# A change to a kernel

A Trainium2 kernel in raw Bass. Each change is traced through the code before it is run; then its result is given, and at the end why.

## The inputs

From the reference program:

~~~python
D_MODEL = 1024
BATCH = 1
SEQ = 512
DEPTH = 2
GRID_W = 64
CTX_LEN = 256
HEAD_DIM = 64
FOURIER_GROUPS = 4
FOURIER_GROUP_DIM = 64
FOURIER_WIDTH = FOURIER_GROUPS * FOURIER_GROUP_DIM
RET_HEADS = 4
RET_DK = 64
RET_DV = 64
RET_QK_WIDTH = RET_HEADS * RET_DK
RET_WIDTH = RET_HEADS * RET_DV
RET_CHUNK = 128
ATT_HEADS = 8
ATT_KV_HEADS = 2
ATT_GROUP = ATT_HEADS // ATT_KV_HEADS
ATT_WIDTH = ATT_HEADS * HEAD_DIM
ATT_KV_WIDTH = ATT_KV_HEADS * HEAD_DIM
WINDOW = 128
ATT_BLOCK = 128
KEY_SPAN = ATT_BLOCK + 2 * WINDOW
D_MIX = FOURIER_WIDTH + RET_WIDTH + ATT_WIDTH
D_FF = 2816
N_MOD = 9
ROPE_BASE = 10000.0
ROPE_AXIS_PAIRS = HEAD_DIM // 4
NORM_EPS = 1e-6
NEG_INF = -1e30
IN_SIZES = (FOURIER_WIDTH, RET_QK_WIDTH, RET_QK_WIDTH, RET_WIDTH, RET_WIDTH, ATT_WIDTH, ATT_KV_WIDTH, ATT_KV_WIDTH)
IN_OFFSETS = tuple(int(o) for o in np.cumsum(IN_SIZES)[:-1])
D_IN = int(sum(IN_SIZES))
kernel_name = 'hybrid_fourier_retention_swa_macaron_dit'
def setup_inputs(seed: int = 0) -> dict:
    key = jax.random.key(seed)
    ks = jax.random.split(key, 16)
    nrm = jax.random.normal
    f32 = jnp.float32
    x = nrm(ks[0], (BATCH, SEQ, D_MODEL), f32)
    c = nrm(ks[1], (BATCH, D_MODEL), f32)
    ctx = nrm(ks[2], (BATCH, CTX_LEN, D_MODEL), f32)
    c_ctx = nrm(ks[3], (D_MODEL,), f32)
    norm_w = 1.0 + 0.05 * nrm(ks[4], (DEPTH, 3, D_MODEL), f32)
    w_ada = nrm(ks[5], (DEPTH, D_MODEL, N_MOD * D_MODEL), f32) * (0.5 * D_MODEL ** -0.5)
    b_ada = 0.02 * nrm(ks[6], (DEPTH, N_MOD * D_MODEL), f32)
    ffn_w_in = nrm(ks[7], (DEPTH, 2, D_MODEL, 2 * D_FF), f32) * (D_MODEL ** -0.5)
    ffn_w_out = nrm(ks[8], (DEPTH, 2, D_FF, D_MODEL), f32) * (D_FF ** -0.5)
    w_in = nrm(ks[9], (DEPTH, D_MODEL, D_IN), f32) * (D_MODEL ** -0.5)
    w_o = nrm(ks[10], (DEPTH, D_MIX, D_MODEL), f32) * (D_MIX ** -0.5)
    base_logit = jnp.asarray(np.log(2.0 ** (5.0 + np.arange(RET_HEADS)) - 1.0).astype(np.float32))
    ret_decay = base_logit[None, None, :] + 0.1 * nrm(ks[11], (DEPTH, 2, RET_HEADS), f32)
    ret_gn_w = 1.0 + 0.05 * nrm(ks[12], (DEPTH, RET_WIDTH), f32)
    attn_sink = 0.5 * nrm(ks[13], (DEPTH, ATT_HEADS), f32)
    final_norm_w = 1.0 + 0.05 * nrm(ks[14], (D_MODEL,), f32)
    return {'x': x, 'c': c, 'ctx': ctx, 'c_ctx': c_ctx, 'norm_w': norm_w, 'w_ada': w_ada, 'b_ada': b_ada,
            'ffn_w_in': ffn_w_in, 'ffn_w_out': ffn_w_out, 'w_in': w_in, 'w_o': w_o, 'ret_decay': ret_decay,
            'ret_gn_w': ret_gn_w, 'attn_sink': attn_sink, 'final_norm_w': final_norm_w}
def setup_inputs(seed=0):
    import zlib
    import numpy as np
    out = dict(_drawn_inputs(seed))
    spreads = {}
    factors = {'ret_gn_w': 8.0, 'attn_sink': 44.893}
    for name, (base, spread) in spreads.items():
        noise = np.random.default_rng([zlib.crc32(name.encode()), seed]).standard_normal(out[name].shape)
        drawn = base * np.exp(spread * noise) if base else spread * noise
        out[name] = jnp.asarray(drawn.astype(out[name].dtype))
    for name, factor in factors.items():
        out[name] = (out[name] * factor).astype(out[name].dtype)
    return out
~~~

## The kernel

This version passes the check below. Parts that the changes do not touch are left out, as marked.

~~~python
import numpy as np
import concourse.bass as bass
from concourse import mybir
from contextlib import ExitStack
P = 128
D = 1024
KD = D // P
SEQ = 512
CTX = 256
TOK = SEQ + CTX
DEPTH = 2
DFF = 2816
HALF = DFF // P // 2
NMOD = 9
MT = NMOD * KD
HD = 64
RH = 4
AH = 8
EPS = 1e-6
NEG = -1e30
U_D = 896
WIN_TILES = 16
F_T, RQ_T, RK_T, RV_T, RG_T, AQ_T, AK_T, AV_T = 0, 2, 4, 6, 8, 10, 14, 15
ROPE_TILES = [2, 3, 4, 5, 10, 11, 12, 13, 14]
# ... lines 25 to 31 stand in the diff
    dft = np.stack([np.cos(ang), np.sin(ang)])
    g = np.arange(HD, dtype=np.float64)
    ang = 2 * np.pi * ((g[:, None] * g[None]) % HD) / HD
# ... lines 35 to 43 left out
    dist = (np.arange(U_D)[None] - 384.0) - np.arange(P)[:, None]
# ... lines 45 to 54 left out
def transformer(nc, x, c, ctx_in, c_ctx, norm_w, w_ada, b_ada, ffn_w_in, ffn_w_out, w_in, w_o,
# ... lines 56 to 60 left out
    ds = bass.ds
    ctx = ExitStack()
    with ctx:
        def sem(name):
            return ctx.enter_context(nc.semaphore(name))
# ... lines 66 to 71 left out
        at = nc.sbuf_base - total
# ... lines 73 to 75 left out
        a0, x0, m0 = start["ahi"], start["xhi"], start["m"]
        def place(name, shape, dt, offset):
            return nc.alloc_sbuf_tensor_at(name, shape, dt, offset=offset)
        def sb(name, shape, dt=f32):
            return ctx.enter_context(nc.sbuf_tensor(name, shape, dt))
        h = place("h", [P, KD, TOK], f32, start["h"])
        xhi = place("xhi", [P, KD, TOK], f32r, start["xhi"])
        xlo = place("xlo", [P, KD, TOK], f32r, start["xlo"])
        ahi = place("ahi", [P, HALF, TOK], f32r, start["ahi"])
        alo = place("alo", [P, HALF, TOK], f32r, start["alo"])
        raw = place("raw", [P, 2, HALF, P], f32, start["raw"])
        whi = place("whi", [P, 2, HALF, P], f32r, start["whi"])
        wlo = place("wlo", [P, 2, HALF, P], f32r, start["wlo"])
        ada = place("ada", [P, 2, KD, P], f32, start["ada"])
        rstd = place("rstd", [P, TOK], f32, m0)
# ... lines 91 to 97 stand in the diff
        dft_sb = place("dft_sb", [P, 2, SEQ // P, SEQ], f32, t0)
        rope_sb = place("rope_sb", [P, 2, SEQ], f32, m0)
        swapped = place("swapped", [P, SEQ], f32, m0 + 2 * SEQ * 4)
        pq = place("pq", [P, TOK // P, 4 * P], f32, m0)
        strips = place("strips", [P, 2, U_D + 640], f32, t0)
        strip_b = place("strip_b", [P, 640], f32, t0 + 2 * (U_D + 640) * 4)
# ... lines 104 to 119 left out
        ones = sb("ones", [P, P])
        dist_sb = sb("dist_sb", [P, U_D])
        eps = sb("eps", [P, 1])
        bias = sb("bias", [P, DEPTH * MT])
        vecs = sb("vecs", [P, 76])
        cond = sb("cond", [P, KD, 2])
        mod = sb("mod", [P, DEPTH * MT, 2])
        acol = sb("acol", [P, KD, 2])
        gcol = sb("gcol", [P, KD, 2])
        sink = sb("sink", [P, DEPTH * AH])
        lg = sb("lg", [P, DEPTH * 2 * RH])
# ... lines 131 to 139 left out
        pg = [ctx.enter_context(nc.psum_tensor(f"pg{i}", [P, 1024], f32)) for i in range(2)]
        pn = ctx.enter_context(nc.psum_tensor("pn", [P, 1024], f32))
        p67 = ctx.enter_context(nc.psum_tensor("p67", [P, 1024], f32))
        pa = [p67[:, 0:512], p67[:, 512:1024]]
        s_raw = [sem(f"raw_loaded{s}") for s in range(2)]
        s_whi = [sem(f"whi_ready{s}") for s in range(2)]
        s_w = [sem(f"weights_ready{s}") for s in range(2)]
# ... lines 147 to 152 stand in the diff
        s_const = sem("consts_loaded")
        s_vec = sem("vectors_loaded")
        s_x = sem("x_loaded")
# ... lines 156 to 158 left out
        s_cond = sem("cond_ready")
        s_xT = sem("x_transposed")
        s_xTr = [sem(f"x_transposed_read{b}") for b in range(2)]
# ... lines 162 to 174 stand in the diff
        s_rope = [sem(f"rope_loaded{l}") for l in range(DEPTH)]
        s_dft = [sem(f"dft_loaded{l}") for l in range(DEPTH)]
        s_f1 = [sem(f"f1_done{l}") for l in range(DEPTH)]
# ... lines 178 to 211 left out
        phases = []
# ... lines 213 to 230 left out
        def read_value(i, j):
            return j + (pair0(i) + 2)
        def raw_value(i, j):
            kind = phases[i][0]
            if kind == "win":
                return 16 * (first[i][1] + sum(dmas(kind, a) for a in range(j + 1)))
            return j * (16 * dmas(kind, 0)) + 16 * (first[i][1] + dmas(kind, 0))
        def tokens(i):
            kind, l, m = phases[i][:3]
            return SEQ if l == DEPTH - 1 and (kind == "wo" or m == NS - 1) else TOK
        def h_value(m, k):
            if m == 0:
# ... lines 243 to 254 stand in the diff
            return [(n, t, s) for n in blocks for t in range(GROUP) for s in range(KV_HEADS)]
        def local_keys(n):
            if n >= SEQ // P:
# ... lines 258 to 264 left out
        def _(sp):
            for l in range(DEPTH):
                sp.dma_start(rows[0:MT, l, :], b_ada[l].rearrange("(r q) -> r q", q=P)).then_inc(s_rows, 16)
            sp.dma_start(rows[0:48, 2, :], norm_w.rearrange("l i (k q) -> (l i k) q", q=P)).then_inc(s_rows, 16)
            sp.dma_start(rows[48:56, 2, :], c.rearrange("b (k q) -> (b k) q", q=P)).then_inc(s_rows, 16)
            sp.dma_start(rows[56:64, 2, :], c_ctx.rearrange("(k q) -> k q", q=P)).then_inc(s_rows, 16)
            sp.dma_start(rows[64:68, 2, :], ret_gn_w.rearrange("l (k q) -> (l k) q", q=P)).then_inc(s_rows, 16)
            sp.dma_start(consts[:, :], small).then_inc(s_const, 16)
            for tt in range(TOK // P):
# ... lines 274 to 289 stand in the diff
                if phases[i][0] == "wo":
                    sp.dma_start(raw[:, s, 0:4], src[0]).then_inc(s_raw[s], 16)
                    for v in range(KV_HEADS):
                        sp.dma_start(raw[HD * v:HD * v + HD, s, 4:8], src[1 + v]).then_inc(s_raw[s], 16)
                else:
                    sp.dma_start(raw[:, s, 0:phases[i][5]], src).then_inc(s_raw[s], 16)
            def ffn_in_src(l, m, col):
                return ffn_w_in[l, m % 3 // 2][:, col].rearrange("(k p) n -> p k n", p=P)
            for i, (kind, l, m, hf, units, kt) in enumerate(phases):
# ... lines 299 to 340 stand in the diff
                                         ).then_inc(s_dft[l], 16)
                        if AQ_T <= n < AK_T:
                            sp.wait_ge(s_w[n % 2], j0 + n // 2)
                            for v in range(KV_HEADS):
                                c0 = AQ_COL + (v * GROUP + n - AQ_T) * HD
                                src = w_in[l][:, c0:c0 + HD].rearrange("(k p) n -> p k n", p=P)
                                sp.dma_start(raw[:, n % 2, 0:KD, v * HD:(v + 1) * HD], src
                                             ).then_inc(s_raw[n % 2], 16)
                        else:
                            c0 = n * P
                            src = w_in[l][:, c0:c0 + P].rearrange("(k p) n -> p k n", p=P)
                            load_unit(i, n % 2, n // 2, src, j0 + n // 2)
                else:
                    with sp.Fori(0, units // 2) as j:
                        for s in range(2):
                            cols = ds(j * (2 * P) + s * P, P)
# ... lines 357 to 369 left out
        def _(pool):
            nc.gpsimd.memset(eps[:, :], EPS).then_inc(s_ones, 1)
            nc.gpsimd.memset(ones[:, :], 1.0).then_inc(s_ones, 1)
        @blk.tensor
        def _(pe):
            def split_product(s, kt, i, hi, lo, t, before):
                parts = [(0, SEQ)] + ([(SEQ, TOK)] if t == TOK else [])
                last = None
                for k in range(kt):
                    if before is not None:
                        before(k)
                    for n, (w, v) in enumerate(((whi, hi), (whi, lo), (wlo, hi))):
                        for p0, p1 in parts:
                            last = nc.tensor.matmul(pg[s][:, p0:p1], w[:, s, k], v[:, k, p0:p1],
                                                    start=(k == 0 and n == 0), stop=(k == kt - 1 and n == 2))
                last.then_inc(s_unit[s], 1)
            def unit(i, s, j, hi, lo, t, before=None):
# ... lines 387 to 400 stand in the diff
                last = nc.tensor.transpose(pn[:, r * P:r * P + n], rows[0:n, r, :], ident[0:n, 0:n])
            last.then_inc(s_rowsT, 1)
            for tt in range(TOK // P):
                pe.wait_ge(s_x, 16 * (TOK // P))
                if tt >= 2:
                    pe.wait_ge(s_xTr[tt % 2], tt // 2)
                for k in range(KD):
                    last = nc.tensor.transpose(pg[tt % 2][:, k * P:(k + 1) * P], xtok[:, tt, k * P:(k + 1) * P],
# ... lines 409 to 425 stand in the diff
                for s in range(2):
                    pe.wait_ge(s_free[s], read_value(i, WIN_TILES // 2 - 1))
                pe.wait_ge(s_zr[l], len(ROPE_TILES))
                for tt in range(nt):
                    if tt >= 2:
                        pe.wait_ge(s_pq[l], tt - 1)
                    for ft in range(2):
                        last = nc.tensor.matmul(pa[tt % 2][:, ft * 256:ft * 256 + 256],
                                                z[:, F_T + ft, tt * P:(tt + 1) * P], cs64, start=True, stop=True)
                    last.then_inc(s_f1[l], 1)
                pe.wait_ge(s_pq[l], nt)
                pe.wait_ge(s_dft[l], 16)
                for ft in range(2):
                    dst = (pn, pg[0])[ft]
                    for tt in range(nt):
                        for cs in range(2):
                            w = pq[:, tt, ft * 256 + cs * P:ft * 256 + cs * P + P]
                            if tt < SEQ // P:
                                last = nc.tensor.matmul(dst[:, 0:SEQ], w, dft_sb[:, cs, tt],
# ... lines 445 to 543 left out
                def att_out(pr):
# ... lines 545 to 547 left out
                    nc.tensor.transpose(pa[1][:, 0:P], otok[:, pr % 2], ident).then_inc(s_oT[l], 1)
                att_scores(0)
                pe.wait_ge(s_var2[l], 1)
                for q in range(len(units) + 3):
# ... lines 552 to 557 left out
                    if q < len(units):
                        att_transpose(q)
            for i, (kind, l, m, hf, units, kt) in enumerate(phases):
                t = tokens(i)
# ... lines 562 to 583 stand in the diff
                    while n < WIN_TILES:
                        e = n
                        while e < WIN_TILES and win_tokens(l, e) == win_tokens(l, n):
                            e += 2
                        runs.append((n // 2, e // 2, win_tokens(l, n)))
# ... lines 589 to 595 stand in the diff
                    pe.wait_ge(s_y[l], y_count(l))
                    with pe.Fori(0, units // 2) as j:
                        unit(i, 0, j, xhi, xlo, t)
                        unit(i, 1, j, xhi, xlo, t)
            for s in range(2):
                pe.wait_ge(s_free[s], h_value(NS, KD - 2))
            for tt in range(SEQ // P):
                if tt >= 2:
                    pe.wait_ge(s_fo, tt - 1)
                for k in range(KD):
                    last = nc.tensor.transpose(pg[tt % 2][:, k * P:(k + 1) * P], h[:, k, tt * P:(tt + 1) * P], ident)
                last.then_inc(s_fT, 1)
        @blk.scalar
        def _(act):
# ... lines 610 to 614 left out
            def split_hi(i, s, j, after=None):
                act.wait_ge(s_raw[s], raw_value(i, j))
                if i or not isinstance(j, int) or j:
                    act.wait_ge(s_unit[s], j + pair0(i))
                nk = phases[i][5]
                nc.scalar.copy(whi[:, s, 0:nk], raw[:, s, 0:nk]).then_inc(s_whi[s], 1)
# ... lines 621 to 623 left out
            for tt in range(0, TOK // P, 2):
                act.wait_ge(s_xT, tt + 1)
                nc.scalar.copy(h[:, :, tt * P:(tt + 1) * P], pg[0][:, :].rearrange("p (k t) -> p k t", k=KD)
                               ).then_inc(s_xTr[0] if tt < 4 else s_free[0], 1)
            split_hi(0, 0, 0)
            split_hi(0, 1, 0)
# ... lines 630 to 659 stand in the diff
                for tt in range(nt):
                    act.wait_ge(s_f1[l], tt + 1)
                    length = SEQ if tt < SEQ // P else CTX
                    nc.scalar.mul(pq[:, tt], pa[tt % 2], float((length * HD) ** -0.5)).then_inc(s_pq[l], 1)
                for ft in range(2):
                    act.wait_ge(s_f2[l], ft + 1)
                    nc.scalar.copy(xhi[:, ft, 0:tq], (pn, pg[0])[ft][:, 0:tq]).then_inc(s_yhi[l], 1)
# ... lines 667 to 691 left out
                for q in range(len(units) + 4):
                    if q < len(units):
# ... lines 694 to 700 left out
                        nc.scalar.activation(esink[:, q % 2:q % 2 + 1], sink[:, hd:hd + 1], ACT.Exp,
                                             bias=negm[:, q % 2:q % 2 + 1])
                        nc.scalar.activation(prob[:, q % 2, 0:w], pg[q % 2][:, TOK - w:TOK], ACT.Exp,
                                             bias=negm[:, q % 2:q % 2 + 1], accum_out=den[:, q % 2:q % 2 + 1]
                                             ).then_inc(s_p[l], 1)
                    if 1 <= q <= len(units):
# ... lines 707 to 711 left out
                        nc.scalar.copy(probT[:, (q - 1) % 2, nb * P:(nk + 2) * P], pn[:, 512:512 + (nk + 2 - nb) * P]
                                       ).then_inc(s_ptc[l], 1)
                    if q >= 4 and q % 2 == 0:
                        pr = (q - 4) // 2
# ... lines 716 to 721 stand in the diff
                more = i + 1 < len(phases)
                if kind in ("in", "win") and hf == 0:
                    norm(m)
                if kind == "in":
                    def step(f, nxt, jn):
                        act.wait_ge(s_unit[0], f + (j0 + 1))
                        if hf or not isinstance(f, int) or f:
                            if isinstance(f, int) and f == 0:
                                act.wait_ge(s_a[m, 0], HALF)
                            else:
                                act.wait_ge(s_a[m, hf], f)
                        nc.scalar.activation(gate[:, 0:t], pg[0][:, 0:t], ACT.Silu).then_inc(s_free[0], 1)
                        split_hi(nxt, 0, jn)
                        split_hi(nxt, 1, jn)
                    step(0, i, 1)
                    with act.Fori(1, HALF - 1) as f:
# ... lines 738 to 749 stand in the diff
                        act.wait_ge(s_unit[s], j0 + n // 2 + 1)
                        if RG_T <= n < AQ_T:
                            nc.scalar.activation(z[:, n, 0:tw], pg[s][:, 0:tw], ACT.Silu).then_inc(s_free[s], 1)
                        else:
                            scaled = RK_T <= n < RV_T or AQ_T <= n < AK_T
                            nc.scalar.mul(z[:, n, 0:tw], pg[s][:, 0:tw], HD ** -0.5 if scaled else 1.0
                                          ).then_inc(s_free[s], 1)
                        nxt, jn = (i, n // 2 + 1) if n + 2 < WIN_TILES else (i + 1, 0)
# ... lines 758 to 768 left out
        def _(dve):
# ... lines 770 to 774 left out
            def split_lo(i, s, j):
                dve.wait_ge(s_whi[s], j + (pair0(i) + 1))
                nk = phases[i][5]
                nc.vector.tensor_sub(wlo[:, s, 0:nk], raw[:, s, 0:nk], whi[:, s, 0:nk].bitcast(f32)
                                     ).then_inc(s_w[s], 1)
# ... lines 780 to 790 left out
            dve.wait_ge(s_vec, 16 * 3)
            link(nc.vector.tensor_scalar(lgt[:, 1], lg[:, :], -1.0, None, ALU.mult))
            nc.vector.tensor_tensor(lgt[:, 0], lg[:, :], lgt[:, 1], ALU.max).then_inc(s_lgd, 1)
# ... lines 794 to 797 left out
            link(nc.vector.tensor_tensor(lgt[:, 0], lgt[:, 0], nlg[:, :], ALU.add))
            link(nc.vector.tensor_tensor(lgt[:, 2], lgt[:, 2], nlg[:, :], ALU.add))
            link(nc.vector.reciprocal(lgt[:, 0], lgt[:, 0]))
            link(nc.vector.tensor_tensor(lgt[:, 2], lgt[:, 2], lgt[:, 0], ALU.mult))
            link(nc.vector.tensor_tensor(lgt[:, 2], lgt[:, 2], lgt[:, 1], ALU.mult))
            link(nc.vector.scalar_tensor_tensor(lg[:, :], lg[:, :], 0.0, lgt[:, 2], ALU.min, ALU.subtract))
# ... lines 804 to 835 stand in the diff
            def add_branch(i, s, j, n):
                dve.wait_ge(s_unit[s], j + (pair0(i) + 1))
                t = tokens(i)
                col = slice(n, n + 1) if isinstance(n, int) else ds(n, 1)
                for v, (p0, p1) in enumerate([(0, SEQ)] + ([(SEQ, TOK)] if t == TOK else [])):
                    hv = h[:, col, p0:p1].rearrange("p o t -> p (o t)")
                    last = nc.vector.scalar_tensor_tensor(hv, pg[s][:, p0:p1], gcol[:, col, v:v + 1].rearrange(
                        "p o v -> p (o v)"), hv, ALU.mult, ALU.add)
                last.then_inc(s_free[s], 1)
            def y_low(l, k, src, p0, p1, hi_count):
                dve.wait_ge(s_yhi[l], hi_count)
                nc.vector.tensor_sub(xlo[:, k, p0:p1], src, xhi[:, k, p0:p1].bitcast(f32)).then_inc(s_y[l], 1)
            def mix(i, l):
# ... lines 849 to 908 left out
                for q in range(len(units) + 4):
# ... lines 910 to 918 left out
                    if 1 <= q <= len(units):
# ... lines 920 to 925 left out
                        nc.vector.tensor_copy(probT[:, (q - 1) % 2, 0:nb * P], pn[:, 0:nb * P]).then_inc(s_ptl[l], 1)
                        nc.vector.tensor_tensor(rden[:, b], den[:, b], esink[:, b], ALU.add).then_inc(s_den[l], 1)
                        dve.wait_ge(s_den[l], q)
                        link(nc.vector.reciprocal(rden[:, b], rden[:, b]))
                        if q % 2 == 0:
                            pr = q // 2 - 1
                            dve.wait_ge(s_av[l], q)
                            for s in range(2):
                                last = nc.vector.tensor_scalar(otok[:, pr % 2, s * HD:(s + 1) * HD],
                                                               pa[0][:, s * HD:(s + 1) * HD], rden[:, s:s + 1], None,
                                                               ALU.mult)
                            last.then_inc(s_o[l], 1)
                    if q >= 4 and q % 2 == 0:
# ... lines 939 to 945 stand in the diff
                more = i + 1 < len(phases)
                if kind in ("in", "win") and hf == 0:
                    coefficients(m)
                    norm(m)
                if kind == "in":
                    def step(f, nxt, jn):
                        split_lo(nxt, 0, jn)
                        dve.wait_ge(s_unit[1], f + (j0 + 1))
                        dve.wait_ge(s_free[0], read_value(i, f))
                        col = slice(f, f + 1) if isinstance(f, int) else ds(f, 1)
                        hi = ahi[:, col, 0:t].rearrange("p o t -> p (o t)")
                        lo = alo[:, col, 0:t].rearrange("p o t -> p (o t)")
                        nc.vector.tensor_tensor(gate[:, 0:t], gate[:, 0:t], pg[1][:, 0:t], ALU.mult
                                                ).then_inc(s_free[1], 1)
                        dve.wait_ge(s_free[1], read_value(i, f))
                        nc.vector.tensor_copy(hi, gate[:, 0:t]).then_inc(s_ahi[m, hf], 1)
# ... lines 962 to 986 stand in the diff
                        if n in ROPE_TILES:
                            dve.wait_ge(s_free[s], read_value(i, n // 2))
# ... lines 989 to 996 left out
                            nc.vector.tensor_tensor(zn, zn, swapped[:, :], ALU.add).then_inc(s_zr[l], 1)
                        nxt, jn = (i, n // 2 + 1) if n + 2 < WIN_TILES else (i + 1, 0)
# ... lines 999 to 1009 left out
def kernel(**inputs):
# ... lines 1011 to 1015 left out
    for name in INPUTS + list(tables):
        a = np.ascontiguousarray(inputs[name] if name in inputs else tables[name])
        arrays[f"in_{name}"] = a
        args.append(nc.dram_tensor(f"in_{name}", a.shape, mybir.dt.from_np(a.dtype), kind="ExternalInput").ap())
    shape = (1, SEQ, D)
    args.append(nc.dram_tensor("out_h", shape, mybir.dt.float32, kind="ExternalOutput").ap())
    transformer(nc, *args)
    return run_bass_kernel_spmd(nc, [arrays], core_ids=[0]).results[0]["out_h"]
~~~

## The check

Each version is built for the chip and then run in the instruction-level simulator with its race detector on. The run must end, and the outputs must be finite and agree with the reference within bounds. A version can fail by a data race, a semaphore race, a deadlock, NaN or inf, wrong values, a read of memory that it has not written, or a refusal by the build. The simulator fills memory that was never written with NaN and refuses most reads of bytes that still belong to an earlier tile.

## Change 1, to the kernel above

~~~diff
--- before.py
+++ after.py
@@ -25,7 +25,9 @@
 AQ_COL = 1280
 KV_HEADS = 2
 GROUP = AH // KV_HEADS
-ADA_GROUPS = [(0, 16), (16, 38), (38, 64), (64, 88), (88, 110), (110, 144)]
+ADA_FIRST = 16
+ADA_PAIRS = {(0, 0, 0): (16, 11, 1), (0, 0, 1): (40, 11, 1), (0, 1, 0): (64, 11, 1),
+             (1, 0, 0): (88, 11, 3), (1, 0, 1): (116, 11, 3)}
 def constants():
     a = np.arange(SEQ, dtype=np.float64)
     ang = 2 * np.pi * ((a[:, None] * a[None]) % SEQ) / SEQ
@@ -91,7 +93,8 @@
         tnorm = place("tnorm", [P, 2, TOK], f32, m0 + TOK * 4)
         xfull = place("xfull", [P, 2, TOK], f32, m0 + 3 * TOK * 4)
         gate = place("gate", [P, TOK], f32, m0 + TOK * 4)
-        xtok = place("xtok", [P, TOK // P, D], f32, a0)
+        xtok = place("xtok", [P, TOK // P, D], f32, start["alo"])
+        ada_first = place("ada_first", [P, KD, ADA_FIRST * P], f32, x0)
         rows = place("rows", [P, 3, P], f32, m0)
         t0 = a0 + WIN_TILES * TOK * 4
         z = place("z", [P, WIN_TILES, TOK], f32, a0)
@@ -147,6 +150,8 @@
         s_unit = [sem(f"unit_done{s}") for s in range(2)]
         s_free = [sem(f"psum_read{s}") for s in range(2)]
         s_ada = [sem(f"ada_loaded{s}") for s in range(2)]
+        s_ada0 = [sem(f"ada_first_loaded{q}") for q in range(4)]
+        s_ada_first = sem("ada_first_done")
         s_ada_used = sem("ada_used")
         s_mod = sem("mod_ready")
         s_rows = sem("rows_loaded")
@@ -162,13 +167,14 @@
         s_lg = sem("decay_exp")
         s_lgd = sem("decay_ready")
         NS = 3 * DEPTH
-        s_sq = [sem(f"squares{m}") for m in range(NS)]
-        s_squ = [sem(f"squares_used{m}") for m in range(NS)]
-        s_r = [sem(f"rstd_ready{m}") for m in range(NS)]
-        s_t = [sem(f"t_ready{m}") for m in range(NS)]
-        s_xf = [sem(f"xfull_ready{m}") for m in range(NS)]
-        s_xn = [sem(f"xn_ready{m}") for m in range(NS)]
-        s_coef = [sem(f"coef_ready{m}") for m in range(NS)]
+        s_sq = sem("squares")
+        s_acc = sem("squares_summed")
+        s_ss = sem("sum_squares")
+        s_r = sem("rstd_ready")
+        s_t = sem("t_ready")
+        s_xf = sem("xfull_ready")
+        s_xn = sem("xn_ready")
+        s_coef = sem("coef_ready")
         s_ahi = {(m, hf): sem(f"a_hi{m}_{hf}") for m in (0, 2, 3, 5) for hf in range(2)}
         s_a = {(m, hf): sem(f"a_ready{m}_{hf}") for m in (0, 2, 3, 5) for hf in range(2)}
         s_zr = [sem(f"z_roped{l}") for l in range(DEPTH)]
@@ -243,12 +249,28 @@
                 return 1
             i = max(i for i, ph in enumerate(phases) if ph[2] == m - 1)
             return read_value(i, k // 2)
+        def next_norm(i):
+            kind, l, m, hf = phases[i][:4]
+            return m + 1 if (kind == "wo" or (kind == "out" and hf)) and m + 1 < NS else None
         def norm_tokens(m):
             return SEQ if m == NS - 1 else TOK
         def win_tokens(l, n):
             return TOK if l < DEPTH - 1 or n in (4, 5, 6, 7, 14, 15) else SEQ
-        def ada_group(l, m, hf):
-            return {(0, 0, 0): 1, (0, 0, 1): 2, (0, 2, 0): 3, (1, 3, 0): 4, (1, 3, 1): 5}.get((l, m, hf))
+        def ada_runs(i, n):
+            kind, l, m, hf = phases[i][:4]
+            b, first_pairs, second_pairs = ADA_PAIRS.get((l, m % 3 // 2, hf), (0, 0, 0))
+            count = {"in": first_pairs, "out": second_pairs}.get(kind, 0)
+            if kind == "out":
+                b += 2 * first_pairs
+            runs, at = [], 0
+            while at < min(count, n):
+                layer = (b + 2 * at) // MT
+                end = min(count, n, ((layer + 1) * MT - b) // 2)
+                runs.append((at, end, b, layer))
+                at = end
+            if at < n:
+                runs.append((at, n, None, l))
+            return runs
         ret_blocks = TOK // P
         def att_units(l):
             blocks = range(TOK // P if l < DEPTH - 1 else SEQ // P)
@@ -274,16 +296,12 @@
                 src = x[0] if tt < SEQ // P else ctx_in[0]
                 r = tt * P - (0 if tt < SEQ // P else SEQ)
                 sp.dma_start(xtok[:, tt, :], src[r:r + P, :]).then_inc(s_x, 16)
-            def load_ada(t, i=None, layer=None):
-                layer = t // MT if layer is None else layer
-                if i is not None:
-                    sp.wait_ge(s_ada_used, i * 2 + (t - 1))
-                elif t >= 2:
-                    sp.wait_ge(s_ada_used, t - 1)
+            def load_ada(t, i, layer):
+                if not (isinstance(i, int) and t + 2 * i < ADA_FIRST + 2):
+                    sp.wait_ge(s_ada_used, i * 2 + (t - ADA_FIRST - 1))
                 c0 = (t - layer * MT) * P
-                cols = slice(c0, c0 + P) if i is None else ds(i * (2 * P) + c0, P)
-                sp.dma_start(ada[:, t % 2], w_ada[layer][:, cols].rearrange("(k p) n -> p k n", p=P)
-                             ).then_inc(s_ada[t % 2], 16)
+                sp.dma_start(ada[:, t % 2], w_ada[layer][:, ds(i * (2 * P) + c0, P)].rearrange(
+                    "(k p) n -> p k n", p=P)).then_inc(s_ada[t % 2], 16)
             def load_unit(i, s, j, src, wait):
                 if wait is not None:
                     sp.wait_ge(s_w[s], wait)
@@ -299,42 +317,45 @@
                 j0 = pair0(i)
                 if kind == "in":
                     c0 = hf * HALF * P
-                    g = ada_group(l, m, hf)
-                    load_unit(i, 0, 0, ffn_in_src(l, m, slice(c0, c0 + P)), j0 if j0 else None)
-                    load_unit(i, 1, 0, ffn_in_src(l, m, slice(DFF + c0, DFF + c0 + P)), j0 if j0 else None)
-                    if i == 0:
-                        sp.dma_start(dist_sb[:, :], dist).then_inc(s_vec, 16)
-                        sp.dma_start(sink[:, :], attn_sink.rearrange("l n -> (l n)").partition_broadcast(P)
-                                     ).then_inc(s_vec, 16)
-                        sp.dma_start(lg[:, :], ret_decay.rearrange("l d n -> (l d n)").partition_broadcast(P)
-                                     ).then_inc(s_vec, 16)
-                        for t in range(*ADA_GROUPS[0]):
-                            load_ada(t)
-                    if g is not None:
-                        b = ADA_GROUPS[g][0]
-                        load_ada(b)
-                        load_ada(b + 1)
-                    cut = (MT - b) // 2 if g is not None and b < MT < b + 2 * HALF else HALF
-                    for f0, f1, layer in [(1, cut, l)] + ([(cut, HALF, l + 1)] if cut < HALF else []):
-                        with sp.Fori(f0, f1) as f:
-                            load_unit(i, 0, f, ffn_in_src(l, m, ds(f * P + c0, P)), f + j0)
-                            load_unit(i, 1, f, ffn_in_src(l, m, ds(f * P + (DFF + c0), P)), f + j0)
-                            if g is not None:
-                                load_ada(b, f, layer)
-                                load_ada(b + 1, f, layer)
-                    if g is not None:
-                        for t in range(b + 2 * HALF, ADA_GROUPS[g][1]):
-                            load_ada(t)
+                    def load_step(f, b, layer):
+                        load_unit(i, 0, f, ffn_in_src(l, m, ds(f * P + c0, P)), f + j0)
+                        load_unit(i, 1, f, ffn_in_src(l, m, ds(f * P + (DFF + c0), P)),
+                                  f + j0)
+                        if b is not None:
+                            load_ada(b, f, layer)
+                            load_ada(b + 1, f, layer)
                 elif kind == "out":
                     r0 = hf * HALF * P
-                    with sp.Fori(0, units // 2) as j:
+                    def load_step(j, b, layer):
                         for s in range(2):
                             src = ffn_w_out[l, m % 3 // 2][r0:r0 + HALF * P, ds(j * (2 * P) + s * P, P)]
                             load_unit(i, s, j, src.rearrange("(k p) n -> p k n", p=P), j + j0)
+                        if b is not None:
+                            load_ada(b, j, layer)
+                            load_ada(b + 1, j, layer)
+                if kind in ("in", "out"):
+                    for a, e, b, layer in ada_runs(i, units // 2):
+                        if i == 0 and a == 0:
+                            load_unit(i, 0, 0, ffn_in_src(l, m, slice(0, P)), None)
+                            load_unit(i, 1, 0, ffn_in_src(l, m, slice(DFF, DFF + P)), None)
+                            for q in range(4):
+                                cols = slice(q * 4 * P, (q + 1) * 4 * P)
+                                sp.dma_start(ada_first[:, :, cols], w_ada[0][:, cols].rearrange(
+                                    "(k p) n -> p k n", p=P)).then_inc(s_ada0[q], 16)
+                            sp.dma_start(dist_sb[:, :], dist).then_inc(s_vec, 16)
+                            sp.dma_start(sink[:, :], attn_sink.rearrange("l n -> (l n)").partition_broadcast(P)
+                                         ).then_inc(s_vec, 16)
+                            sp.dma_start(lg[:, :], ret_decay.rearrange("l d n -> (l d n)").partition_broadcast(P)
+                                         ).then_inc(s_vec, 16)
+                            load_ada(b, 0, layer)
+                            load_ada(b + 1, 0, layer)
+                            a = 1
+                        with sp.Fori(a, e) as j:
+                            load_step(j, b, layer)
                 elif kind == "win":
                     for n in range(WIN_TILES):
                         if n == 2:
-                            sp.wait_ge(s_xn[m], KD)
+                            sp.wait_ge(s_xn, KD * m + KD)
                             sp.dma_start(rope_sb[:, :, :], rope.rearrange("a p t -> p a t")).then_inc(s_rope[l], 16)
                         if n == 4:
                             sp.dma_start(dft_sb[:, :, :, :], dft.rearrange("a (t p) q -> p a t q", p=P)
@@ -387,14 +408,14 @@
                 pe.wait_ge(s_w[s], j + (pair0(i) + 1))
                 pe.wait_ge(s_free[s], read_value(i, j - 1))
                 split_product(s, phases[i][5], i, hi, lo, t, before)
-            def ada_tile(g, t, i=None):
-                b = ADA_GROUPS[g][0]
-                pe.wait_ge(s_ada[t % 2], 16 * (t // 2 + 1) if i is None else i * 16 + 16 * (t // 2 + 1))
-                col = 2 * (t - b)
-                dst = pa[g % 2][:, col:col + 2] if i is None else p67[:, ds(i * 4 + (512 * (g % 2) + col), 2)]
-                for k in range(KD):
-                    last = nc.tensor.matmul(dst, ada[:, t % 2, k], cond[:, k], start=(k == 0), stop=(k == KD - 1))
-                last.then_inc(s_ada_used, 1)
+            def ada_pair(t, i):
+                pe.wait_ge(s_mod, i + t // 2)
+                for b in range(2):
+                    pe.wait_ge(s_ada[b], i * 16 + (16 * ((t - ADA_FIRST) // 2) + 16))
+                    for k in range(KD):
+                        last = nc.tensor.matmul(pa[0][:, 2 * b:2 * b + 2], ada[:, b, k], cond[:, k],
+                                                start=(k == 0), stop=(k == KD - 1))
+                    last.then_inc(s_ada_used, 1)
             pe.wait_ge(s_rows, 16 * 6)
             pe.wait_ge(s_const, 16)
             for r, n in enumerate((MT, MT, 68)):
@@ -409,17 +430,19 @@
                                                ident)
                 last.then_inc(s_xT, 1)
             pe.wait_ge(s_cond, 1)
-            for t in range(*ADA_GROUPS[0]):
-                ada_tile(0, t)
+            for t in range(ADA_FIRST):
+                pe.wait_ge(s_ada0[t // 4], 16)
+                for k in range(KD):
+                    last = nc.tensor.matmul(pa[1][:, 2 * t:2 * t + 2], ada_first[:, k, t * P:(t + 1) * P], cond[:, k],
+                                            start=(k == 0), stop=(k == KD - 1))
+            last.then_inc(s_ada_first, 1)
             pe.wait_ge(s_ones, 2)
             def norm(m):
                 t = norm_tokens(m)
-                for k in range(KD):
-                    pe.wait_ge(s_sq[m], k + 1)
-                    for p0, p1 in [(0, SEQ)] + ([(SEQ, TOK)] if t == TOK else []):
-                        last = nc.tensor.matmul(pn[:, p0:p1], ones[:, :], xfull[:, k % 2, p0:p1],
-                                                start=(k == 0), stop=(k == KD - 1))
-                    last.then_inc(s_squ[m], 1)
+                pe.wait_ge(s_acc, (KD + 2) * m + 2 + KD)
+                for p0, p1 in [(0, SEQ)] + ([(SEQ, TOK)] if t == TOK else []):
+                    last = nc.tensor.matmul(pn[:, p0:p1], ones[:, :], rstd[:, p0:p1], start=True, stop=True)
+                last.then_inc(s_ss, 1)
             def mix(i, l):
                 nt = TOK // P if l < DEPTH - 1 else SEQ // P
                 tq = nt * P
@@ -562,22 +585,19 @@
                 if kind == "in":
                     if hf == 0:
                         norm(m)
-                    g = ada_group(l, m, hf)
-                    if g is not None and g >= 2:
-                        pe.wait_ge(s_mod, g - 1)
-                    with pe.Fori(0, HALF) as f:
-                        unit(i, 0, f, xhi, xlo, t, lambda k: pe.wait_ge(s_xn[m], k + 1))
-                        unit(i, 1, f, xhi, xlo, t)
-                        if g is not None:
-                            for b in range(2):
-                                ada_tile(g, ADA_GROUPS[g][0] + b, f)
-                    if g is not None:
-                        for at in range(ADA_GROUPS[g][0] + 2 * HALF, ADA_GROUPS[g][1]):
-                            ada_tile(g, at)
+                    for a, e, b, _ in ada_runs(i, units // 2):
+                        with pe.Fori(a, e) as f:
+                            unit(i, 0, f, xhi, xlo, t, lambda k: pe.wait_ge(s_xn, KD * m + k + 1))
+                            unit(i, 1, f, xhi, xlo, t)
+                            if b is not None:
+                                ada_pair(b, f)
                 elif kind == "out":
-                    with pe.Fori(0, units // 2) as j:
-                        unit(i, 0, j, ahi, alo, t, lambda k: pe.wait_ge(s_a[m, hf], k + 1))
-                        unit(i, 1, j, ahi, alo, t)
+                    for a, e, b, _ in ada_runs(i, units // 2):
+                        with pe.Fori(a, e) as j:
+                            unit(i, 0, j, ahi, alo, t, lambda k: pe.wait_ge(s_a[m, hf], k + 1))
+                            unit(i, 1, j, ahi, alo, t)
+                            if b is not None:
+                                ada_pair(b, j)
                 elif kind == "win":
                     norm(m)
                     runs, n = [], 0
@@ -589,7 +609,7 @@
                         n = e
                     for b, e, tw in runs:
                         with pe.Fori(b, e) as j:
-                            unit(i, 0, j, xhi, xlo, tw, lambda k: pe.wait_ge(s_xn[m], k + 1))
+                            unit(i, 0, j, xhi, xlo, tw, lambda k: pe.wait_ge(s_xn, KD * m + k + 1))
                             unit(i, 1, j, xhi, xlo, tw)
                     mix(i, l)
                 else:
@@ -630,30 +650,30 @@
             act.wait_ge(s_lgd, 1)
             link(nc.scalar.activation(lgt[:, 1], lgt[:, 0], ACT.Exp, scale=-1.0))
             nc.scalar.activation(lgt[:, 2], lgt[:, 1], ACT.Ln, bias=1.0).then_inc(s_lg, 1)
+            def square(m, k, s, value):
+                t = norm_tokens(m)
+                col = slice(k, k + 1) if isinstance(k, int) else ds(k, 1)
+                act.wait_ge(s_free[s], value)
+                act.wait_ge(s_acc, (KD + 2) * m + k + 1)
+                nc.scalar.activation(xfull[:, s, 0:t], h[:, col, 0:t].rearrange("p o t -> p (o t)"), ACT.Square
+                                     ).then_inc(s_sq, 1)
             def norm(m):
                 t = norm_tokens(m)
                 act.wait_ge(s_ones, 1)
-                if m == 0:
-                    act.wait_ge(s_free[1], 1)
-                for k in range(KD):
-                    act.wait_ge(s_free[k % 2], h_value(m, k))
-                    if k >= 2:
-                        act.wait_ge(s_squ[m], k - 1)
-                    nc.scalar.activation(xfull[:, k % 2, 0:t], h[:, k, 0:t], ACT.Square).then_inc(s_sq[m], 1)
-                act.wait_ge(s_squ[m], KD)
+                act.wait_ge(s_ss, m + 1)
                 link(nc.scalar.activation(rstd[:, 0:t], pn[:, 0:t], ACT.Ln, bias=eps[:, :], scale=1.0 / D))
-                nc.scalar.activation(rstd[:, 0:t], rstd[:, 0:t], ACT.Exp, scale=-0.5).then_inc(s_r[m], 1)
-                act.wait_ge(s_coef[m], 1)
+                nc.scalar.activation(rstd[:, 0:t], rstd[:, 0:t], ACT.Exp, scale=-0.5).then_inc(s_r, 1)
+                act.wait_ge(s_coef, m + 1)
                 shift = m // 3 * MT + m % 3 * 3 * KD
                 for k in range(KD):
-                    act.wait_ge(s_t[m], k + 1)
+                    act.wait_ge(s_t, KD * m + k + 1)
                     if k >= 2:
-                        act.wait_ge(s_xn[m], k - 1)
+                        act.wait_ge(s_xn, KD * m + k - 1)
                     for v, (p0, p1) in enumerate([(0, SEQ)] + ([(SEQ, TOK)] if t == TOK else [])):
                         for dst in (xfull[:, k % 2, p0:p1], xhi[:, k, p0:p1]):
                             last = nc.scalar.activation(dst, tnorm[:, k % 2, p0:p1], ACT.Identity,
                                                         bias=mod[:, shift + k, v:v + 1], scale=acol[:, k, v:v + 1])
-                    last.then_inc(s_xf[m], 1)
+                    last.then_inc(s_xf, 1)
             def mix(i, l):
                 nt = TOK // P if l < DEPTH - 1 else SEQ // P
                 tq = nt * P
@@ -716,6 +736,9 @@
                         n, t, _ = units[2 * pr]
                         act.wait_ge(s_oT[l], pr + 1)
                         nc.scalar.copy(xhi[:, 4 + t, n * P:(n + 1) * P], pa[1][:, 0:P]).then_inc(s_yhi[l], 1)
+            act.wait_ge(s_free[1], 1)
+            for k in range(KD):
+                square(0, k, k % 2, 1)
             for i, (kind, l, m, hf, units, kt) in enumerate(phases):
                 t = tokens(i)
                 j0 = pair0(i)
@@ -738,12 +761,15 @@
                         step(f, i, f + 1)
                     step(HALF - 1, i + 1, 0)
                 elif kind in ("out", "wo"):
+                    def step(j, nxt, jn):
+                        for s in range(2):
+                            if nxt < len(phases):
+                                split_hi(nxt, s, jn)
+                            if next_norm(i) is not None:
+                                square(next_norm(i), j * 2 + s, s, read_value(i, j))
                     with act.Fori(0, units // 2 - 1) as j:
-                        split_hi(i, 0, j + 1)
-                        split_hi(i, 1, j + 1)
-                    if more:
-                        split_hi(i + 1, 0, 0)
-                        split_hi(i + 1, 1, 0)
+                        step(j, i, j + 1)
+                    step(units // 2 - 1, i + 1, 0)
                 else:
                     for n in range(WIN_TILES):
                         s, tw = n % 2, win_tokens(l, n)
@@ -804,32 +830,39 @@
             link(nc.vector.tensor_scalar(nlg[:, :], lg[:, :], -1.0, None, ALU.mult))
             link(nc.vector.tensor_scalar(lgb[:, 0], lg[:, :], float(CTX), None, ALU.mult))
             link(nc.vector.tensor_scalar(lgb[:, 1], lg[:, :], float(SEQ), None, ALU.mult))
-            def read_mod(g):
-                a, b = ADA_GROUPS[g]
-                dve.wait_ge(s_ada_used, b)
-                nc.vector.tensor_tensor(mod[:, a:b], pa[g % 2][:, 0:2 * (b - a)].rearrange("p (t v) -> p t v", v=2),
-                                        bias[:, a:b].unsqueeze(2).broadcast_to([P, b - a, 2]), ALU.add
+            def read_mod(t, i):
+                dve.wait_ge(s_ada_used, i * 2 + (t - ADA_FIRST + 2))
+                nc.vector.tensor_tensor(mod[:, ds(i * 2 + t, 2)], pa[0][:, 0:4].rearrange("p (t v) -> p t v", v=2),
+                                        bias[:, ds(i * 2 + t, 2)].unsqueeze(2).broadcast_to([P, 2, 2]), ALU.add
                                         ).then_inc(s_mod, 1)
-                dve.wait_ge(s_mod, g + 1)
+            def clear_squares(m):
+                nc.vector.memset(rstd[:, 0:norm_tokens(m)], 0.0).then_inc(s_acc, 2)
+            def sum_squares(m, k, s):
+                t = norm_tokens(m)
+                dve.wait_ge(s_sq, KD * m + k + 1)
+                dve.wait_ge(s_acc, (KD + 2) * m + k + 2)
+                nc.vector.tensor_tensor(rstd[:, 0:t], rstd[:, 0:t], xfull[:, s, 0:t], ALU.add).then_inc(s_acc, 1)
             def coefficients(m):
                 b = m // 3 * MT + (m % 3 * 3 + 1) * KD
+                dve.wait_ge(s_mod, (b + KD) // 2)
                 nc.vector.scalar_tensor_tensor(acol[:, :, :], mod[:, b:b + KD], 1.0,
                                                vecs[:, m * KD:(m + 1) * KD].unsqueeze(2).broadcast_to([P, KD, 2]),
-                                               ALU.add, ALU.mult).then_inc(s_coef[m], 1)
+                                               ALU.add, ALU.mult).then_inc(s_coef, 1)
             def gates(m):
                 b = m // 3 * MT + (m % 3 * 3 + 2) * KD
+                dve.wait_ge(s_mod, (b + KD) // 2)
                 link(nc.vector.tensor_scalar(gcol[:, :, :], mod[:, b:b + KD], 1.0 if m % 3 == 1 else 0.5, None,
                                              ALU.mult))
             def norm(m):
                 t = norm_tokens(m)
-                dve.wait_ge(s_r[m], 1)
+                dve.wait_ge(s_r, m + 1)
                 def low(k):
-                    dve.wait_ge(s_xf[m], k + 1)
+                    dve.wait_ge(s_xf, KD * m + k + 1)
                     nc.vector.tensor_sub(xlo[:, k, 0:t], xfull[:, k % 2, 0:t], xhi[:, k, 0:t].bitcast(f32)
-                                         ).then_inc(s_xn[m], 1)
+                                         ).then_inc(s_xn, 1)
                 for k in range(KD):
                     nc.vector.tensor_tensor(tnorm[:, k % 2, 0:t], h[:, k, 0:t], rstd[:, 0:t], ALU.mult
-                                            ).then_inc(s_t[m], 1)
+                                            ).then_inc(s_t, 1)
                     if k:
                         low(k - 1)
                 low(KD - 1)
@@ -939,7 +972,13 @@
                         pr = (q - 4) // 2
                         n, t, _ = units[2 * pr]
                         y_low(l, 4 + t, pa[1][:, 0:P], n * P, (n + 1) * P, 3 + pr)
-            read_mod(0)
+            clear_squares(0)
+            for k in range(KD):
+                sum_squares(0, k, k % 2)
+            dve.wait_ge(s_ada_first, 1)
+            nc.vector.tensor_tensor(mod[:, 0:ADA_FIRST], pa[1][:, 0:2 * ADA_FIRST].rearrange("p (t v) -> p t v", v=2),
+                                    bias[:, 0:ADA_FIRST].unsqueeze(2).broadcast_to([P, ADA_FIRST, 2]), ALU.add
+                                    ).then_inc(s_mod, ADA_FIRST // 2)
             for i, (kind, l, m, hf, units, kt) in enumerate(phases):
                 t = tokens(i)
                 j0 = pair0(i)
@@ -962,25 +1001,41 @@
                         dve.wait_ge(s_ahi[m, hf], f + 1)
                         nc.vector.tensor_sub(lo, gate[:, 0:t], hi.bitcast(f32)).then_inc(s_a[m, hf], 1)
                         split_lo(nxt, 1, jn)
-                    with dve.Fori(0, HALF - 1) as f:
-                        step(f, i, f + 1)
+                    runs = ada_runs(i, HALF)
+                    for a, e, b, _ in runs:
+                        with dve.Fori(a, e if e < HALF else HALF - 1) as f:
+                            step(f, i, f + 1)
+                            if b is not None:
+                                read_mod(b, f)
                     step(HALF - 1, i + 1, 0)
-                    g = ada_group(l, m, hf)
-                    if g is not None:
-                        read_mod(g)
+                    if runs[-1][2] is not None:
+                        read_mod(runs[-1][2], HALF - 1)
                     if hf == 0:
                         gates(m)
                 elif kind in ("out", "wo"):
+                    nn = next_norm(i)
+                    if nn is not None:
+                        clear_squares(nn)
                     if kind == "wo":
                         gates(m)
-                    with dve.Fori(0, units // 2 - 1) as j:
-                        for s in range(2):
-                            add_branch(i, s, j, j * 2 + s)
-                            split_lo(i, s, j + 1)
+                    for a, e, b, _ in ada_runs(i, units // 2 - 1):
+                        with dve.Fori(a, e) as j:
+                            for s in range(2):
+                                add_branch(i, s, j, j * 2 + s)
+                                split_lo(i, s, j + 1)
+                                if nn is not None:
+                                    sum_squares(nn, j * 2 + s, s)
+                            if b is not None:
+                                read_mod(b, j)
                     for s in range(2):
-                        add_branch(i, s, units // 2 - 1, units - 2 + s)
+                        n = units - 2 + s
+                        add_branch(i, s, units // 2 - 1, n)
+                        if nn is not None and s:
+                            sum_squares(nn, n, s)
                         if more:
                             split_lo(i + 1, s, 0)
+                        if nn is not None and not s:
+                            sum_squares(nn, n, s)
                 else:
                     for n in range(WIN_TILES):
                         s = n % 2
~~~

### Trace

**Step 1, the hunks.**
- Constants: `ADA_GROUPS` becomes `ADA_FIRST = 16` and `ADA_PAIRS`.
- Layout: `xtok` moves from `a0` to `start["alo"]`; new `ada_first` at `x0`, 8*2048*4 = 65536 bytes per partition.
- Semaphores: new `s_ada0[4]`, `s_ada_first`, `s_acc`, `s_ss`; the per-norm lists become single cumulative counters.
- Helpers: `next_norm`, `ada_runs`.
- SP: `load_ada` takes a pair index; loads follow `ada_runs`; four large DMAs fill `ada_first`.
- PE: `ada_pair` into `pa[0]`, first tiles into `pa[1]`; `norm` becomes one product of `ones` with `rstd`.
- ACT: squares move into the "out"/"wo" steps.
- DVE: `read_mod` per pair; `clear_squares` and `sum_squares` accumulate into `rstd`.

**Step 2, tile coverage.** MT = 72, total 144, HALF = 11, out units//2 = 4. Bases: 0..16 first; 16..38 and 38..40; 40..62 and 62..64; 64..86 and 86..88; 88..110 and 110..116; 116..138 and 138..144. There is no hole or overlap. The layer crossing is base 64: runs (0,4,64,0) and (4,11,64,1); at i = 4, `c0` = -1024 and i*256 = 1024, so column 0 of layer 1. Base 86 gives layer 1, column 14*128. Correct.

**Step 3, are modulation values ready when used?** `s_mod` counts tile pairs, the first increment being 8.
- coefficients(0) waits 8, met by the first read.
- gates(0) waits 12; after the "in" loop the count is 19.
- coefficients(1) waits 20 = 8+11+1. gates(1) waits 24 and coefficients(2) 32; the second half reaches 32.
- gates(2) waits 36 against 43; coefficients(3) 44 against 44.
- gates(3) 48 against 55; coefficients(4) 56, gates(4) 60 and coefficients(5) 68 against 72.

ACT reads shift columns after `act.wait_ge(s_coef, m + 1)`, which follows the same DVE wait. Every threshold is reached before its wait could block.

**Step 4, the ada ring.** Tile T reuses slot T%2 after tile T-2, so `s_ada_used` must reach T-17; `i * 2 + (t - ADA_FIRST - 1)` is that. T = 16, 17 skip the wait. PE waits `i * 16 + (16 * ((t - 16) // 2) + 16)`: 16 for pair 0, 32 for pair 1, 192 for base 38. The next load to a slot follows consumption, so no two DMAs in flight share a count. DVE waits 2n+2 used tiles for pair n. PE before pair n waits `s_mod >= 8+n`, so the previous pair's read of `pa[0]` has finished; bank conflicts between pairs are closed there. First tiles use `pa[1]`, another bank; each start/stop group completes before the next begins there.

**Step 5, can the ada chain deadlock?** At "in" step f, SP loads both units f, then pair f after pair f-1 is used. PE pair f-1 needs `read_mod(f-2)`, behind DVE step f-2. DVE step f needs units f+1, which SP reaches after pair f. Followed through, the chain leads from DVE step f back to DVE step f-2, an earlier trip. At f = 10, DVE needs the "out" units 0, which SP issues before that phase's ada loads. For count 3, DVE `ada_runs(i, 3)` gives (0,3), so all reads precede its peeled last trip; for count 1 it gives (0,1),(1,3). PE and SP use 4. Counts match, with no cycle.

**Step 6, ada_first bytes.** `xhi` and `xlo` take 24576 each, so it extends 16384 beyond them; the offsets in lines 66 to 75 are left out. If `ahi` follows, 16384 < 33792 leaves `alo` free, and `xtok` (24576) fits in `alo` (33792). First overwrite: ACT writes `xhi` after `s_coef`, hence after `s_mod` 8, hence after `s_ada_first`, set by PE's last matmul. The Trainium skill (TensorE: Matmul & The Clock Gate) states that matmuls complete in program order, so all `ada_first` reads are over. `xlo` and `ahi` writes come later still. PE waits `s_ada0[t // 4]` at 16 for each quarter.

**Step 7, squares counter.** `s_acc` grows by 2+8 = 10 per norm. Square k waits 10m+k+1; sum k waits 10m+k+2 and then adds one.
- k = 0, 1: the clear (10m+2) suffices.
- k = 2: 10m+3 means sum 0 is done, so slot 0 is free.
- k = 7: 10m+8 means sum 5 is done.

PE waits 10m+10, all sums. Each in-place add on `rstd` waits for its predecessor's completion, which the same-engine hazard requires. Only DVE increments it, in order, so no ambiguous wait arises.

Are increments of 2 and 8 on VectorE legal? The Trainium skill's overview says compute semaphores increment by 1, yet prints no refusal of a larger value. This remains a residual build risk.

**Step 8, ACT/DVE interleave in "out".** ACT: split_hi(0,j+1), square(2j), split_hi(1,j+1), square(2j+1). DVE: add_branch(2j), split_lo(0), sum(2j), add_branch(2j+1), split_lo(1), sum. square(2j) needs only add_branch(2j) and sum(2j-2). The last trip has DVE sum(6) after split_lo slot 0, and sum(7) before split_lo slot 1; ACT issues split_hi slot 1 before square 7, so both orders advance. In the final phase `next_norm` is None, and on its last trip `nxt < len(phases)` fails, so ACT emits nothing there.

**Step 9, the m region.** `rstd` at m0 covers `rows`. Is the memset after PE's reading of `rows`? DVE uses `lgt[:, 2]`, written by ACT after it waited for x transposes, which follow the row transposes on PE; the exact DVE wait lies in the omitted lines 794 to 797. In "wo", `pq` covers `rstd` and part of `xfull`; DVE's `y_low` waits on `s_yhi`, behind `s_f2`, before the clear; ACT's square then waits for the clear through `s_acc`. `rope_sb` is loaded only after `s_xn >= KD*m + KD`. `gate` does not touch `rstd` or `xfull`.

**Step 10, remaining norm waits.** m = 0 squares wait `s_free[1] >= 1` and `s_free[0] >= 1`, covering both engines' h copies. Later squares wait `read_value(i, j)`, after the add to that column. Ln writes `rstd` after `s_ss`, so PE has read it. `s_t`, `s_xf` and `s_xn` are offset by 8m, and each has one incrementing engine. `pn`'s earlier readers precede the `s_acc` chain. For norm 5 every `rstd` and h slice is SEQ, matching the last "wo". Summing squares before the ones product is the same arithmetic apart from rounding.

**Step 11, weighing.** No printed path shows a race, a short count or a cycle. The riskiest access is the memory overlay `ada_first` over `xhi`, closed for timing by `dve.wait_ge(s_ada_first, 1)` ahead of `s_mod` and `s_coef`. Residual doubt lies in the hidden offsets, expressions such as integer plus loop register, and the increments above 1. The forecast is a pass.

Verdict before the run: it passes the check (chance of passing: 79 in 100).

### Result

The version passed the check.

## Why change 1 passed

A near version failed with a semaphore race:

~~~text
SemaphoreRace: PE (I-961) waits for semaphore $112 ada_first_loaded >= 16, which can be met by SP (I-100) (incremented it to 16) and also by SP (I-103) (incremented it to 64): on hardware the wait may pass after either.
~~~

From that version to this one:

~~~diff
--- before.py
+++ after.py
@@ -151,5 +151,5 @@
         s_free = [sem(f"psum_read{s}") for s in range(2)]
         s_ada = [sem(f"ada_loaded{s}") for s in range(2)]
-        s_ada0 = sem("ada_first_loaded")
+        s_ada0 = [sem(f"ada_first_loaded{q}") for q in range(4)]
         s_ada_first = sem("ada_first_done")
         s_ada_used = sem("ada_used")
@@ -342,5 +342,5 @@
                                 cols = slice(q * 4 * P, (q + 1) * 4 * P)
                                 sp.dma_start(ada_first[:, :, cols], w_ada[0][:, cols].rearrange(
-                                    "(k p) n -> p k n", p=P)).then_inc(s_ada0, 16)
+                                    "(k p) n -> p k n", p=P)).then_inc(s_ada0[q], 16)
                             sp.dma_start(dist_sb[:, :], dist).then_inc(s_vec, 16)
                             sp.dma_start(sink[:, :], attn_sink.rearrange("l n -> (l n)").partition_broadcast(P)
@@ -432,5 +432,5 @@
             pe.wait_ge(s_cond, 1)
             for t in range(ADA_FIRST):
-                pe.wait_ge(s_ada0, 16 * (t // 4 + 1))
+                pe.wait_ge(s_ada0[t // 4], 16)
                 for k in range(KD):
                     last = nc.tensor.matmul(pa[1][:, 2 * t:2 * t + 2], ada_first[:, k, t * P:(t + 1) * P], cond[:, k],
~~~

The easiest place to break was the staged load of `ada_first`. Four DMAs are issued with no wait between them, and PE starts on the first quarter while the others may still be landing. Here each quarter has its own counter: the DMA ends with `.then_inc(s_ada0[q], 16)` and PE waits `pe.wait_ge(s_ada0[t // 4], 16)`. Only one DMA can bring that counter to 16, its full count, so the wait covers the quarter read by tiles 4q to 4q+3.

The near version differs only in this. One `s_ada0` took 64 from the four DMAs, and PE waited `16 * (t // 4 + 1)`: 16, 32, 48, 64. The message names the wait for 16, which I-100 could meet (to 16) and also I-103 (to 64).

The rule is in the message and in the Trainium skill's DMA page, which agree: DMAs complete out of order across engines, so two in flight on one semaphore can fill each other's count, and the page asks for one semaphore per in-flight slot. `s_rows`, waited at `16 * 6` for six DMAs, shows a shared counter waited only at its full total.

The trace in hindsight. The forecast was right. Step 6 holds the deciding line, "PE waits `s_ada0[t // 4]` at 16 for each quarter", but states it as a fact without asking what a shared counter would do; step 4 gives the in-flight reasoning only for `s_ada`. Step 11 ranked the `ada_first` overlay as riskiest instead.

Step 6's adjacency of `xhi`, `xlo`, `ahi` and `alo` rested on left-out layout lines, and step 9's order of `rows` against the memset on a left-out DVE wait. The pass settles, for build and simulator, the doubts over those offsets, over `s_acc` and `s_mod` increments of 2 and 8, and over loop-register index expressions. A chip was not run.

To carry over. When a change splits one load into several DMAs in flight together and the consumer waits for each part, check that each part has its own semaphore. A shared one is sound only when each increment that a wait does not count is ordered after that wait or after the increments it counts; with parts in flight together and unordered, that means waiting at the sum of all their increments.
